# A change to a kernel

A Trainium2 kernel in Tile. Each change is traced through the code before it is run; then its result is given, and at the end why.

## The inputs

From the reference program:

~~~python
D_MODEL = 1024
BATCH = 1
SEQ = 2048
DEPTH = 1
CHUNK = 64
MEM_LEN = 256
FOX_HEADS = 8
FOX_HEAD_DIM = 64
FOX_WIDTH = FOX_HEADS * FOX_HEAD_DIM
POOL_WIDTH = D_MODEL - FOX_WIDTH
POOL_WINDOWS = (2, 4, 8, 16)
POOL_GROUPS = len(POOL_WINDOWS)
POOL_GROUP_DIM = POOL_WIDTH // POOL_GROUPS
IN_COLS = 3 * FOX_WIDTH + POOL_WIDTH + FOX_HEADS
MEM_HEADS = 4
MEM_HEAD_DIM = 128
MEM_WIDTH = MEM_HEADS * MEM_HEAD_DIM
D_FF = ((-(-8 * D_MODEL // 3) + 255) // 256) * 256
Q_BLOCK = 128
EPS = 1e-6
kernel_name = "fox_pool_hybrid_encoder"
_drawn_inputs = setup_inputs
def setup_inputs(seed: int = 0) -> dict:
    key = jax.random.key(seed)
    ks = jax.random.split(key, 24)
    f32 = jnp.float32
    D = D_MODEL
    def nrm(k, shape, fan_in):
        return jax.random.normal(k, shape, f32) * (fan_in ** -0.5)
    def gain(k, shape):
        return 1.0 + 0.05 * jax.random.normal(k, shape, f32)
    return {
        "x": jax.random.normal(ks[0], (BATCH, SEQ, D), f32),
        "mem": jax.random.normal(ks[1], (BATCH, MEM_LEN, D), f32),
        "g_mix": gain(ks[2], (DEPTH, D)),
        "w_in": nrm(ks[3], (DEPTH, D, IN_COLS), D),
        "b_forget": 3.0 + 0.5 * jax.random.normal(ks[4], (DEPTH, FOX_HEADS), f32),
        "g_q_fox": gain(ks[5], (DEPTH, FOX_HEAD_DIM)),
        "g_k_fox": gain(ks[6], (DEPTH, FOX_HEAD_DIM)),
        "w_pool": nrm(ks[7], (DEPTH, POOL_GROUPS, POOL_GROUP_DIM, POOL_GROUP_DIM), POOL_GROUP_DIM),
        "pool_scale": gain(ks[8], (DEPTH, POOL_WIDTH)),
        "w_out": nrm(ks[9], (DEPTH, D, D), D),
        "g_mem_q": gain(ks[10], (DEPTH, D)),
        "g_mem_kv": gain(ks[11], (DEPTH, D)),
        "w_mem_q": nrm(ks[12], (DEPTH, D, MEM_WIDTH), D),
        "w_mem_kv": nrm(ks[13], (DEPTH, D, 2 * MEM_WIDTH), D),
        "g_q_mem": gain(ks[14], (DEPTH, MEM_HEAD_DIM)),
        "g_k_mem": gain(ks[15], (DEPTH, MEM_HEAD_DIM)),
        "w_mem_out": nrm(ks[16], (DEPTH, MEM_WIDTH, D), MEM_WIDTH),
        "g_ffn": gain(ks[17], (DEPTH, D)),
        "w_gate_up": nrm(ks[18], (DEPTH, D, 2 * D_FF), D),
        "w_down": nrm(ks[19], (DEPTH, D_FF, D), D_FF),
    }
def setup_inputs(seed=0):
    import zlib
    import numpy as np
    out = dict(_drawn_inputs(seed))
    spreads = {}
    factors = {'g_q_fox': 6.075,
     'g_k_fox': 5.966,
     'g_mem_q': 8.0,
     'g_mem_kv': 8.0,
     'g_q_mem': 8.0,
     'g_k_mem': 8.0,
     'g_ffn': 8.0}
    for name, (base, spread) in spreads.items():
        noise = np.random.default_rng([zlib.crc32(name.encode()), seed]).standard_normal(out[name].shape)
        drawn = base * np.exp(spread * noise) if base else spread * noise
        out[name] = __import__('jax').numpy.asarray(drawn.astype(out[name].dtype))
    for name, factor in factors.items():
        out[name] = (out[name] * factor).astype(out[name].dtype)
    return out
~~~

## The kernel

This version passes the check below. Parts that the changes do not touch are left out, as marked.

~~~python
from contextlib import ExitStack
import concourse.bass as bass
import concourse.tile as tile
from concourse import mybir
from concourse.masks import make_identity
from concourse._compat import with_exitstack
F32 = mybir.dt.float32
F32R = mybir.dt.float32r
AF = mybir.ActivationFunctionType
ALU = mybir.AluOpType
AX = mybir.AxisListType
PSUM = bass.MemoryType.PSUM
DRAM = bass.MemoryType.DRAM
P = 128
S = 2048
D = 1024
KD = D // P
NT = S // P
# ... lines 19 to 25 left out
MW = MH * P
FF = 2816
NF = FF // P
# ... lines 29 to 33 left out
def block_kernel(ctx: ExitStack, tc: tile.TileContext, x, xT, memT, cols, rows, w_qkvf, w_p, w_pool, w_out,
                 w_mem_q, w_mem_kv, w_mem_out, w_gu, w_down, g_ffn_row, out):
    nc = tc.nc
    EN = mybir.EngineType
    in_order = lambda *more: tc.manual_schedule(engines={EN.PE, *more})
    act, dve, pool, pe, sp = nc.scalar, nc.vector, nc.gpsimd, nc.tensor, nc.sync
    def opened(stack, name, bufs=1, **kw):
# ... lines 41 to 43 left out
    def sub_hi(lo, src, hi, eng=None):
        (eng or dve).tensor_tensor(out=lo, in0=src, in1=f(hi), op=ALU.subtract)
    def mm3(ps, st, mv, first, last, goes_on=False):
        (sh, sl), (mh, ml) = st, mv
        pe.matmul(ps, lhsT=sh, rhs=mh, start=first, stop=False, skip_group_check=goes_on)
        pe.matmul(ps, lhsT=sh, rhs=ml, start=False, stop=False, skip_group_check=goes_on)
        pe.matmul(ps, lhsT=sl, rhs=mh, start=False, stop=last, skip_group_check=goes_on)
# ... lines 51 to 58 left out
    dr = opened(ctx, "dr", space=DRAM)
# ... lines 60 to 91 left out
    h2d = [dr.tile([P, D], F32, name=f"h2d{n}") for n in range(NT)]
    xTk = xT.rearrange("(k p) t -> p k t", p=P)
    B = 256
# ... lines 95 to 102 left out
    class Slots:
# ... lines 104 to 106 left out
        def take(self, dt):
            n = self.free.pop(0)
            return n, self.pl.tile(self.shape, dt, tag=f"{self.name}{n}", name=f"{self.name}{n}", bufs=1)
    xsl = Slots(xp, [P, 2, B], "xl", 9)
    xlow = []
    def x_load(b, src=xTk, qs=range(4)):
        while len(xlow) > 4:
            xsl.free.append(xlow.pop(0))
        tiles = []
# ... lines 116 to 120 left out
    def x_split(tiles, part=None, qs=range(4)):
        for q in qs:
# ... lines 123 to 125 left out
            if part is not None:
                sq = xp.tile([P, 2, B], F32, tag="xsq", name="xsq", bufs=2)[:] if q else part
                act.activation(sq, raw[:], AF.Square, scale=1.0 / 32.0)
                if q:
                    pool.tensor_tensor(out=part, in0=part, in1=sq, op=ALU.add)
            m, lo = xsl.take(F32R)
            sub_hi(lo[:], raw[:], hi[:])
            xsl.free.append(n)
            xlow.append(m)
            tiles[q] = hi, lo
    def x_part(tiles, k):
        return tuple(t_[:, k % 2] for t_ in tiles[k // 2])
    def x_parts(tiles):
        return tuple(zip(*(x_part(tiles, k) for k in range(KD))))
    def split_gain(hi, lo, raw, gain):
        act.activation(hi, raw, AF.Copy, scale=gain)
        dve.scalar_tensor_tensor(out=lo, in0=raw, scalar=gain, in1=f(hi), op0=ALU.mult, op1=ALU.subtract)
    def split(hi, lo, raw, gain=None, eng=None):
        if gain is None:
            act.copy(hi, raw)
            sub_hi(lo, raw, hi, eng)
        else:
            split_gain(hi, lo, raw, gain)
# ... lines 149 to 153 left out
    with ExitStack() as c0:
# ... lines 155 to 157 left out
        def token_sums(part):
            ssp = tpp.tile([P, 2], F32, tag="ss", name="ss", bufs=1)
            for j in range(2):
                for c in range(2):
                    pe.matmul(ssp[:, j:j + 1], lhsT=part[:, c, j * P:(j + 1) * P], rhs=ones[:, 0:1], start=c == 0,
# ... lines 163 to 170 left out
        first = in_order(EN.DVE, EN.Activation, EN.Pool, EN.SP)
        first.__enter__()
# ... lines 173 to 178 left out
        def load_kv(k):
            wk[k] = w_in_hi(k, F32)[:, :2 * MW]
            sp.dma_start(wk[k], w_mem_kv[k * P:(k + 1) * P, :])
        def split_kv(k):
            t_ = slab(k % 3, dt=F32R)
            hi, lo = t_[:, :2 * MW], t_[:, 2 * MW:]
            split(hi, lo, wk[k], g_mem_kv[:, k:k + 1])
            return hi, lo
        def load_w_in(k):
            n, raw = wsl.take(F32) if k < KD - 1 else (None, slab(3))
            w_raw[k] = n, raw[:, :QKVF]
            sp.dma_start(w_raw[k][1], w_qkvf[k * P:(k + 1) * P, :])
        def split_w_in(k):
            n, raw = w_raw[k]
            whi[k] = w_in_hi(k, F32R)
            wlo[k] = wsl.take(F32R)[1]
            split(whi[k][:], wlo[k][:], raw, g_mix[:, k:k + 1])
            wsl.free.append(n)
# ... lines 197 to 201 left out
        mpart = xp.tile([P, 2, B], F32, tag="part", name="part", bufs=1)
        mr = cst.tile([P, 2], F32, name="mr")
        for k in range(KD):
# ... lines 205 to 210 left out
            for m in range(2):
                ms_ = slice(m * P, (m + 1) * P)
                for a in range(2):
                    as_ = slice(a * MW, (a + 1) * MW)
                    mm3(kv[m][a][:], (mh[:, ms_], ml[:, ms_]), (wh[:, as_], wl[:, as_]), k == 0, k == KD - 1)
# ... lines 216 to 224 left out
            if k == 5:
                part = xp.tile([P, 2, B], F32, tag="part", name="part", bufs=1)
                x_split(xt, part[:])
# ... lines 228 to 232 left out
        mks, msk = ([zp.tile([P, MH, P], F32, tag="st", name="mks", bufs=4) for _ in range(2)] for _ in range(2))
# ... lines 234 to 236 left out
        for n in range(2, 4):
            sp.dma_start(mkvd[n], f(mkv[n]))
        kvs.close()
        def mem_key_norms():
            for m in range(2):
                act.activation(msk[m][:], mks[m][:], AF.Square)
                ms = zp.tile([P, MH], F32, tag="mkms", name="mkms", bufs=2)
                dve.tensor_reduce(out=ms[:], in_=msk[m][:], axis=AX.X, op=ALU.add)
# ... lines 245 to 248 left out
        def mem_keys():
            for m in range(2):
# ... lines 251 to 253 left out
                ms_ = slice(m * P, (m + 1) * P)
                split_gain(mkh[:, :, ms_], mkl[:, :, ms_], tp[:], gk_mem)
            for n in range(2):
                sp.dma_start(mkvd[n], f(mkv[n]))
        with ExitStack() as c1:
            zpp = opened(xstack, "zpp", space=PSUM)
            def project(i, j, hs, ls, ns, k_outer=False):
                zps = {n: zpp.tile([P, ZB], F32, tag="z", name="zps", bufs=4) for n in ns}
                ts = slice(j * P, (j + 1) * P)
                for k, n in ([(k, n) for k in range(KD) for n in ns] if k_outer else [(k, n) for n in ns for k in range(KD)]):
                    sl = slice(n * ZB, (n + 1) * ZB)
                    mm3(zps[n][:], (hs[k][:, ts], ls[k][:, ts]), (whi[k][:, sl], wlo[k][:, sl]), k == 0, k == KD - 1)
# ... lines 266 to 271 left out
            ssp = token_sums(part)
# ... lines 273 to 277 left out
            def normed_heads(i, z):
# ... lines 279 to 283 left out
                sp.dma_start(vd[:, :, i, :].rearrange("h p c -> p h c"), vq[:, :1024].rearrange("p (h c) -> p h c", h=H))
                dve.tensor_tensor(out=fl[:, :, i], in0=z[:, 1536:1544], in1=bfor, op=ALU.add)
# ... lines 286 to 289 left out
                dve.tensor_reduce(out=ms[:], in_=qf, axis=AX.X, op=ALU.add)
# ... lines 291 to 304 left out
            def to_heads(i, zr, qs):
                for q in qs:
# ... lines 307 to 312 left out
                    sp.dma_start(qkT[q][:, :, i * P:(i + 1) * P].rearrange("h p t -> p h t"), st[:])
            wp = opened(lstack, "wp")
            def project_p(hs, ls, zs, ks):
                per = NG // len(zs)
                for k, g in ([(k, g) for k in ks for g in range(NG)] if per == 1 else
                             [(k, g) for g in range(NG) for k in ks]):
                    mm3(zs[g // per][:, g % per], (wph[k][:, g * P:(g + 1) * P], wpl[k][:, g * P:(g + 1) * P]),
                        (hs[k], ls[k]), k == 0, k == KD - 1)
            def load_w_p(pl, k):
# ... lines 322 to 324 left out
                sp.dma_start(w_raw[k], w_p[k * P:(k + 1) * P, :])
            def split_w_p(k):
                split(wph[k][:], wpl[k][:], w_raw[k], g_mix[:, k:k + 1])
# ... lines 328 to 330 left out
            for b in range(NB):
                hs, ls = x_parts(xt)
                for j in range(2):
# ... lines 334 to 340 left out
                    else:
# ... lines 342 to 346 left out
                        if j == 0:
                            ssp = token_sums(part)
                        zps.update(project(i, j, hs, ls, range(1, 4)))
# ... lines 350 to 356 left out
                    if j == 0:
                        if b + 1 < NB:
                            part = xp.tile([P, 2, B], F32, tag="part", name="part", bufs=1)
                            x_split(xt, part[:])
# ... lines 361 to 365 left out
            zs = [zpp.tile([P, 2, B], F32, tag="z", name="zp", bufs=4) for _ in range(NG)]
            to_heads(NT - 2, zr, (3,))
# ... lines 368 to 377 left out
            to_heads(NT - 1, zr, range(4))
            first.__exit__(None, None, None)
    cdr = cd[:].rearrange("(h i) t -> h (i t)", h=H)
    def load_values(h):
        v = hp.tile([P, NT, P], F32R, tag="v", name="v", bufs=2)
        sp.dma_start(f(v[:]), vd[h])
        return v
    def load_head(h, pl, queue=sp):
# ... lines 386 to 393 left out
    with xstack:
        wq_ = opened(xstack, "wo_pool", side="right")
        pt = opened(xstack, "pt", side="right")
        def load_split(pl, src, name, eng=None):
            hi = pl.tile([P, 512], F32R, name=name + "h")
            lo = pl.tile([P, 512], F32R, name=name + "l")
            raw = zp.tile([P, 4, P], F32, tag="st", name="wr", bufs=4)
            sp.dma_start(raw[:] if len(src.shape) == 3 else raw[:].rearrange("p a c -> p (a c)"), src)
            split(hi[:], lo[:], raw[:].rearrange("p a c -> p (a c)"), eng=eng)
            return hi, lo
# ... lines 404 to 415 left out
        def windows(b, zs, rb, prev):
            pT = pt.tile([P, NG, HIS + B], F32, tag="pT", name="pT", bufs=2)
            if prev is None:
                pool.memset(pT[:, :, :HIS], 0.0)
            else:
                dve.tensor_copy(pT[:, :, :HIS], prev[:, :, B:B + HIS])
            per = NG // len(zs)
            for i, z in enumerate(zs):
# ... lines 424 to 427 left out
            for st in range(NG):
# ... lines 429 to 431 left out
                dve.tensor_tensor(out=nx[:, st:, lead:], in0=cur[:, st:, lead:],
                                   in1=cur[:, st:, lead - sh:HIS + B - sh], op=ALU.add)
                dve.scalar_tensor_tensor(out=mixed[:, st], in0=nx[:, st, HIS:], scalar=1.0 / (2 * sh),
                                         in1=pT[:, st, HIS:], op0=ALU.mult, op1=ALU.subtract)
                if b == 0:
                    dve.tensor_tensor(out=mixed[:, st, :HIS], in0=nx[:, st, HIS:2 * HIS], in1=pinv[:, st],
                                      op=ALU.mult)
                    dve.tensor_tensor(out=mixed[:, st, :HIS], in0=mixed[:, st, :HIS], in1=pT[:, st, HIS:2 * HIS],
                                      op=ALU.subtract)
# ... lines 441 to 446 left out
        def pooled(mxh, mxl):
            poh = pt.tile([P, NG, B], F32R, tag="poh", name="poh")
            pol = pt.tile([P, NG, B], F32R, tag="pol", name="pol")
            for i in range(2):
                op = zpp.tile([P, 2, B], F32, tag="z", name="op", bufs=4)
                for j in range(2):
                    g = 2 * i + j
                    mm3(op[:, j], (wph2[:, g], wpl2[:, g]), (mxh[:, g], mxl[:, g]), True, True)
# ... lines 455 to 458 left out
        def out_pool(b, poh, pol):
            for j in range(2):
                i = 2 * b + j
                ts = slice(j * P, (j + 1) * P)
                xr = pt.tile([P, D], F32, tag="xr", name="xr", bufs=4)
                sp.dma_start(xr[:], x[i * P:(i + 1) * P, :])
                for a in range(2):
                    ps = tpp.tile([P, 512], F32, tag="tp", name="oo", bufs=3)
                    for g in range(NG):
                        mm3(ps[:], (poh[:, g, ts], pol[:, g, ts]), (wop[g, a][0][:], wop[g, a][1][:]),
                            g == 0, g == NG - 1)
                    as_ = slice(a * 512, (a + 1) * 512)
                    dve.tensor_tensor(out=xr[:, as_], in0=ps[:], in1=xr[:, as_], op=ALU.add)
                pool.dma_start(h1d[i][:], xr[:])
        def cumulated():
            HN = H * NT
# ... lines 475 to 480 left out
            dve.scalar_tensor_tensor(out=e[:], in0=mn[:], scalar=2.0, in1=flv, op0=ALU.mult, op1=ALU.subtract)
            act.activation(e[:], e[:], AF.Exp)
            act.activation(e[:], e[:], AF.Ln, bias=ones[:, 0:1], scale=1.0)
            dve.tensor_tensor(out=e[:], in0=mn[:], in1=e[:], op=ALU.subtract)
            tots = pt.tile([P, H, NT], F32, name="tots")
            car = pt.tile([P, H, NT], F32, name="car")
# ... lines 487 to 490 left out
            for i in range(1, NT):
                pool.tensor_tensor(out=car[:, :, i:i + 1], in0=car[:, :, i - 1:i], in1=tots[:, :, i - 1:i], op=ALU.add)
            yield
            loc = tpp.tile([P, HN], F32, tag="ss", name="loc", bufs=1)
            pe.matmul(loc[:], lhsT=utri[:], rhs=e[:], start=True, stop=True)
            dve.tensor_tensor(out=e[:], in0=loc[:], in1=car[:].rearrange("p h i -> p (h i)"), op=ALU.add)
            yield
# ... lines 498 to 500 left out
            sp.dma_start(cd[:], mn[:])
            yield
        with in_order():
            prev, mxs, pos, cum = None, {}, {}, cumulated()
            for n in range(NB + 2):
                if n < NB:
# ... lines 507 to 509 left out
                    else:
                        zs = [zpp.tile([P, 2, B], F32, tag="z", name="zp", bufs=4) for _ in range(2)]
# ... lines 512 to 523 left out
                    if 1 <= n <= 3:
                        next(cum)
                    prev, *mxs[n] = windows(n, zs, rb, prev)
                if n == 5:
                    head0 = load_head(0, hpa)
                if n == NB:
                    lstack.close()
                    hp = opened(hps, "hp")
                    v0 = load_values(0)
                if n - 2 >= 0:
                    out_pool(n - 2, *pos.pop(n - 2))
                if 0 <= n - 1 < NB:
                    pos[n - 1] = pooled(*mxs.pop(n - 1))
# ... lines 537 to 545 left out
    def load_cat(i):
        c = hp.tile([P, NT, P], F32R, tag="v", name="v", bufs=2)
        cats[i] = c[:, :NG], c[:, NG:2 * NG], f(c[:, 2 * NG:3 * NG])
        sp.dma_start(cats[i][2], catT[i // 4][:, i % 4 * P:(i % 4 + 1) * P].rearrange("(k p) t -> p k t", p=P))
    def split_cat(i):
        hi, lo, raw = cats[i]
        dve.tensor_copy(hi, raw)
        sub_hi(lo, raw, hi)
    with ExitStack() as c0:
# ... lines 555 to 560 left out
        def later(n, fn):
            due.append([n, fn])
# ... lines 563 to 568 left out
        def score_items(unit):
# ... lines 570 to 574 left out
            for q in range(4):
# ... lines 576 to 578 left out
                unit["rows"].append(s)
                cm = hp.tile([P, 512], F32, tag="cm", name="cm", bufs=3)
                w_ = (q + 1) * P
                pool.affine_select(out=cm[:, :w_], in_=cb[:, 512 * b:512 * b + w_], pattern=[[-1, w_]],
                                   compare_op=ALU.is_ge, fill=BIG, base=q * P, channel_multiplier=1)
                mx = tpool.tile([P, 5], F32, tag="mx", name="mx", bufs=8)
                for c in range(b + 1):
                    w = min(512, n - 512 * c)
                    wn = max(256, w)
                    cs = slice(512 * c, 512 * c + w)
                    ps = sps.tile([P, 512], F32, tag="s", name="sps", bufs=3)
                    for a, kk in enumerate((kh, kl)):
                        pe.matmul(ps[:, :wn], lhsT=qs[:, i * P:(i + 1) * P], rhs=kk[:, 512 * c:512 * c + wn],
                                  start=(a == 0), stop=(a == 1))
                    dve.tensor_tensor_reduce(out=s[:, cs], in0=ps[:, :w], in1=(cm[:, :w] if c == b else cb[:, cs]),
                                             scale=1.0, scalar=BIG, op0=ALU.add, op1=ALU.min, accum_out=mx[:, c:c + 1])
                    if c == b:
                        ng = mx[:, 4:5] if b else mx[:, 0:1]
                        if b:
                            later(3, lambda mx=mx, ng=ng: dve.tensor_reduce(out=ng, in_=mx[:, :b + 1], axis=AX.X,
                                                                             op=ALU.min))
                        def expo(s=s, l=l, q=q, ng=ng, n=n, g=0):
                            w2 = min(1024, n - 1024 * g)
                            sl = slice(1024 * g, 1024 * g + w2)
# ... lines 603 to 606 left out
                    yield True
            later(EX + X2 + INV, lambda: inverse(unit))
        def inverse(unit):
# ... lines 610 to 612 left out
            pool.tensor_tensor(out=li[:], in0=l[:, :, 0], in1=l[:, :, 1], op=ALU.add)
            dve.reciprocal(li[:], li[:])
            sp.dma_start(ld[4 * h + b].rearrange("q t -> t q"), li[:])
            later(BACK, lambda: inverse_back(unit))
        def inverse_back(unit):
            h, b = unit["u"]
            unit["lb"] = lbs = tpool.tile([DH, 512], F32, tag="lbs", name="lbs", bufs=3)
            sp.dma_start(lbs[:], ld[4 * h + b].rearrange("q t -> (q t)").partition_broadcast(DH))
        def finish(unit, acc):
# ... lines 622 to 624 left out
            dve.tensor_tensor(out=fo[:], in0=acc[:DH, :], in1=fo[:], op=ALU.add)
# ... lines 626 to 631 left out
        def value_items(unit):
# ... lines 633 to 637 left out
            state = dict(n=0)
# ... lines 639 to 643 left out
            def step(flush=False):
# ... lines 645 to 649 left out
            for j in range(nk):
# ... lines 651 to 660 left out
                sl = slice(q0 * P, 512)
# ... lines 662 to 672 left out
                wait.append([lag, (j, qa, ph, pl)])
                step()
                yield True
            def drain():
                step(True)
# ... lines 678 to 680 left out
        units = [dict(u=(h, b)) for h in range(H) for b in range(NT // 4)]
# ... lines 682 to 685 left out
        def load_w_of():
            parts = halves(hpa)
            for n, (hi, lo) in enumerate(parts):
                wof[n // 2, n % 2] = hi, lo
                def load(n=n, hi=hi, lo=lo):
                    g, a = n // 2, n % 2
                    raw = spool.tile([P, 512], F32, tag="s0", name="wofr", bufs=4)
                    sp.dma_start(raw[:], w_out[g * P:(g + 1) * P, a * 512:(a + 1) * 512])
                    later(14, lambda: split(hi, lo, raw[:], eng=pool))
                later(4 + 4 * n, load)
        def load_w_q():
            parts = halves(hpb)
            for c in range(4):
                raw = spool.tile([P, 1024], F32, tag="s1", name="wqr", bufs=4)
                sp.dma_start(raw[:].rearrange("p (k c) -> p k c", k=2),
                             w_mem_q[c * 2 * P:(c + 1) * 2 * P, :].rearrange("(k p) c -> p k c", p=P))
                for n in range(2 * c, 2 * c + 2):
                    wq[n] = hi, lo = parts[n]
                    job = lambda hi=hi, lo=lo, n=n, v=raw[:, n % 2 * 512:(n % 2 + 1) * 512]: \
                          split(hi, lo, v, g_mem_q[:, n:n + 1])
                    if n < 2:
                        later(8 + 2 * n, job)
                    else:
                        rest.append(job)
        def all_scores():
            for un in units:
# ... lines 712 to 717 left out
                yield from score_items(un)
# ... lines 719 to 721 left out
        def all_values():
            for un in units:
                yield from value_items(un)
        with in_order(EN.DVE, EN.Activation):
            sg, vg = all_scores(), all_values()
            lead, more = 0, True
            while True:
                if more and lead < LEAD:
                    n = next(sg, None)
                    more = n is not None
                    lead += more
                else:
                    n = next(vg, None)
                    if n is None:
                        break
                    lead -= 1
                tick()
            while due:
                tick()
    def turn(bank, src, n, hi, lo, gain=None):
        for q in range(0, n, 4):
            tp = bank()
            for e_ in range(4):
                pe.transpose(tp[:, e_], src[:, q + e_], ident[:])
            if gain is None:
                act.copy(hi(q), tp[:])
                sub_hi(lo(q), tp[:], hi(q))
            else:
                act.activation(hi(q), tp[:], AF.Copy, scale=gain)
                dve.scalar_tensor_tensor(out=lo(q), in0=tp[:], scalar=gain, in1=f(hi(q)), op0=ALU.mult,
                                         op1=ALU.subtract)
    FT = 512
# ... lines 754 to 759 stand in the diff
        n = SLABS.index(op)
        hi, lo = (slab(2 * (n % 2) + c, (hpa, hpb)[n // 2], F32R) for c in range(2))
        ops[op] = [(hi[:, j * FT:(j + 1) * FT], lo[:, j * FT:(j + 1) * FT]) for j in range(4)]
    def token_ops(ps_, j, raw, sums, names, eng=dve):
        x = dict(zip(("x11", "x12", "x21", "x22"), raw))
        for n, nm in enumerate(("x11", "x12", "x21", "x22")):
            sp.dma_start(x[nm], hTd[2 * ps_ + n // 2][j + 4 * (n % 2)])
        tt = lambda o, p_, q_, op, e_=dve: e_.tensor_tensor(out=o, in0=p_, in1=q_, op=op)
        put = lambda nm, v: split(*ops[nm][j], v) if nm in names else None
        put("x11", x["x11"])
        put("x12", x["x12"])
        s1, s2 = sums
        tt(s1, x["x21"], x["x22"], ALU.add)
        tt(s2, s1, x["x11"], ALU.subtract)
        put("s2", s2)
        put("s1", s1)
        put("x22", x["x22"])
        tt(x["x21"], x["x11"], x["x21"], ALU.subtract, eng)
        tt(x["x12"], x["x12"], s2, ALU.subtract, eng)
        for nm, v in (("s3", x["x21"]), ("s4", x["x12"])):
            if nm in names:
                put(nm, v)
            else:
                pool.dma_start(late_d[nm][j][:], v)
    LATE = 4
    def turn_normed(i, q, hn, tp):
        for e_ in range(4):
            pe.transpose(tp[:, e_], hn[:, e_ * P:(e_ + 1) * P], ident[:])
        st = hp.tile([P, 4, P], F32, tag="cm", name="hst", bufs=3)
        dve.tensor_tensor(out=st[:], in0=tp[:], in1=gffn[:, q:q + 4].unsqueeze(2).to_broadcast([P, 4, P]), op=ALU.mult)
        pool.dma_start(hTd[i // 4][q:q + 4, :, i % 4 * P:(i % 4 + 1) * P].rearrange("k p t -> p k t"), st[:])
    def raw_in_v(j):
        v = hp.tile([P, 4, FT], F32, tag="v", name="xraw", bufs=2)
        return [v[:, n] for n in range(4)], [hp.tile([P, FT], F32, tag="cm", name="xsum", bufs=3)[:] for _ in range(2)]
    with ExitStack() as c0:
# ... lines 795 to 799 left out
        def h1t(i):
            h1 = tk.tile([P, D], F32, tag="h1", name="h1", bufs=6)
            sp.dma_start(h1[:], h1d[i][:])
            return h1
        h1s = {}
        def load_tile(i):
            h1s[i] = h1t(i)
            for c in (i, i + 1):
                if c < NT and c not in cats:
                    load_cat(c)
                    split_cat(c)
        def out_fox(i, a):
            h1, (hi, lo, _) = h1s[i], cats[i]
            ps = bigp.tile([P, 512], F32, tag="mm", name="mmps", bufs=2)
            for g in range(NG):
                mm3(ps[:], (hi[:, g], lo[:, g]), wof[g, a], g == 0, g == NG - 1)
            as_ = slice(a * 512, (a + 1) * 512)
            dve.tensor_tensor(out=h1[:, as_], in0=ps[:], in1=h1[:, as_], op=ALU.add)
        def transposed(src, n, hi, lo, gain=None):
            turn(lambda: bigp.tile([P, 4, P], F32, tag="tp", name="tp2", bufs=2), src, n, hi, lo, gain)
# ... lines 820 to 830 left out
        def query_norm(r, hTh, hTl):
            ps = bigp.tile([P, 512], F32, tag="mm", name="mmps", bufs=2)
            for k in range(KD):
                mm3(ps[:], (hTh[:, k], hTl[:, k]), wq[k], k == 0, k == KD - 1)
            mq = hp.tile([P, MH, P], F32, tag="cm", name="mq", bufs=3)
            act.activation(mq[:].rearrange("p h d -> p (h d)"), ps[:], AF.Copy, scale=r[:])
            sq = hp.tile([P, MH, P], F32, tag="cm", name="mqsq", bufs=3)
            act.activation(sq[:], mq[:], AF.Square)
            ms4 = tk.tile([P, MH], F32, tag="ms4", name="ms4", bufs=2)
            dve.tensor_reduce(out=ms4[:], in_=sq[:], axis=AX.X, op=ALU.add)
# ... lines 841 to 849 left out
        def softmax(mqh, mql):
            sc = bigp.tile([P, MH, MEM], F32, tag="sc", name="scps", bufs=1)
            for h in range(MH):
                mm3(sc[:, h], (mqh[:, h], mql[:, h]), (mkh[:, h], mkl[:, h]), True, True)
            ng = tk.tile([P, MH], F32, tag="ng4", name="ng4", bufs=2)
            dve.tensor_reduce(out=ng[:], in_=sc[:], axis=AX.X, op=ALU.max, negate=True)
# ... lines 856 to 862 left out
        def weights_tm(pm, pTh, pTl, j):
            ts = slice(j * P, (j + 1) * P)
            transposed(pm[:].rearrange("p h (m t) -> p (h m) t", m=2), 2 * MH,
                       lambda q: pTh[:].rearrange("p h m t -> p (h m) t")[:, q:q + 4, ts],
                       lambda q: pTl[:].rearrange("p h m t -> p (h m) t")[:, q:q + 4, ts])
        def mem_values(pTh, pTl):
            moh = tk.tile([P, MH, B], F32R, tag="moh", name="moh", bufs=1)
            mol = tk.tile([P, MH, B], F32R, tag="mol", name="mol", bufs=1)
            for h2 in range(2):
                mo = bigp.tile([P, 2, B], F32, tag="mo", name="mops", bufs=2)
                for e_ in range(2):
                    h = 2 * h2 + e_
                    hs_ = slice(h * P, (h + 1) * P)
                    for m in range(2):
                        mm3(mo[:, e_], (mvh[:, m, hs_], mvl[:, m, hs_]), (pTh[:, h, m], pTl[:, h, m]), m == 0, m == 1)
# ... lines 878 to 880 left out
        def mem_out(i, h1, mo, a):
            ts = slice((i % 2) * P, (i % 2 + 1) * P)
            as_ = slice(a * 512, (a + 1) * 512)
            ps = bigp.tile([P, 512], F32, tag="mm", name="mmps", bufs=2)
            for k in range(MH):
                mm3(ps[:], (mo[0][:, k, ts], mo[1][:, k, ts]), (wm[k, a][0][:], wm[k, a][1][:]),
                    k == 0, k == MH - 1)
            dve.tensor_tensor(out=h1[:, as_], in0=ps[:], in1=h1[:, as_], op=ALU.add)
            if a == 1:
                pool.dma_start(h2d[i][:], h1[:])
                if i >= NT - LATE:
# ... lines 892 to 900 left out
        def ffn_turn(i):
            hn = hns.pop(i)
            for q in range(0, KD, 4):
                turn_normed(i, q, hn[:, q * P:(q + 4) * P], bigp.tile([P, 4, P], F32, tag="tp", name="tp2", bufs=2))
        with in_order(EN.SP):
            qd, mqd, qtd, pmd, pts, mod = {}, {}, {}, {}, {}, {}
            for n in range(2):
# ... lines 908 to 910 left out
                if n == 0:
                    for job in rest:
                        job()
# ... lines 914 to 918 left out
            for n in range(NT + 1):
                if n < NT:
                    mqd[n] = query_norm(*qd.pop(n))
                if n - 5 in hns and n < NT:
# ... lines 923 to 925 left out
                if i < NT and i not in h1s:
# ... lines 927 to 930 left out
                if n < 2:
                    for e_ in range(2 * n, 2 * n + 2):
                        sp.dma_start(f(mkv[e_][:]), mkvd[e_])
                elif n < 4:
                    for h in range(2 * n - 4, 2 * n - 2):
                        for a in range(2):
                            wm[h, a] = hi, lo = [w4.tile([P, 512], F32R, name=f"wm{h}{a}{c}") for c in "hl"]
                            raw = hp.tile([P, 512], F32, tag="cm", name="wmr", bufs=3)
                            sp.dma_start(raw[:], w_mem_out[h * P:(h + 1) * P, a * 512:(a + 1) * 512])
                            split(hi[:], lo[:], raw[:])
                i = n - 3
                if i % 2 == 1 and 0 <= i < NT:
                    mod[i // 2] = mem_values(*pts.pop(i // 2))
                i = n - 1
                if 0 <= i < NT:
                    pmd[i] = softmax(*qtd.pop(i))
                i = n - 2
                if 0 <= i < NT:
                    if i % 2 == 0:
                        pts[i // 2] = [tk.tile([P, MH, 2, B], F32R, tag=t, name=t, bufs=1) for t in ("pTh", "pTl")]
                    weights_tm(pmd.pop(i), *pts[i // 2], i % 2)
                i = n - 4
                if ahead:
                    out_fox(n + 2, 0)
                elif i < NT:
                    mem_out(i, h1s[i], mod[i // 2], 0)
                if n + 1 < NT:
                    qd[n + 1] = query(h1s[n + 1])
                if ahead:
                    out_fox(n + 2, 1)
                elif i < NT:
                    mem_out(i, h1s.pop(i), mod[i // 2], 1)
                if n < NT:
                    qtd[n] = query_t(mqd.pop(n))
                if n == NT - 1:
                    for op in SLABS:
                        slab_op(op)
                for j in range(max(0, 2 * (n - NT + 1)), 2 * (n - NT + 2)):
                    token_ops(0, j, *raw_in_v(j), SLABS, pool)
            out_mem = lambda i, a: mem_out(i, h1s[i], mod[i // 2], a)
            out_mem(NT - 3, 0)
            weights_tm(pmd.pop(NT - 1), *pts[NT // 2 - 1], 1)
            out_mem(NT - 3, 1)
            ffn_turn(NT - 5)
            mod[NT // 2 - 1] = mem_values(*pts.pop(NT // 2 - 1))
            for i in range(NT - 2, NT):
                for a in range(2):
                    out_mem(i, a)
# ... lines 979 to 997 stand in the diff
            for a, hv in enumerate(halves):
                sp.dma_start(hv, h2d[i][:, a * FT:(a + 1) * FT])
                act.activation(bank(6 + a), hv, AF.Square, scale=1.0 / 32.0, accum_out=ms[:, a:a + 1])
            pool.tensor_tensor(out=ms[:, 0:1], in0=ms[:, 0:1], in1=ms[:, 1:2], op=ALU.add)
            r = fb.tile([P, 1], F32, tag="fr", name="fr", bufs=2)
            rsqrt(r[:], ms[:, 0:1])
            for hv in halves:
                act.activation(hv, hv, AF.Copy, scale=r[:])
            def turns_():
                for a, hv in enumerate(halves):
# ... lines 1008 to 1014 stand in the diff
            sp.dma_start(raw[:], w_gu[t].rearrange("p (k a c) -> p k a c", k=KD, a=2))
            b = {(kh, a): raw[:, 4 * kh:4 * kh + 4, a] for kh in range(2) for a in range(2)}
            quad = lambda v: v.rearrange("p (k c) -> p k c", k=4)
            sum_ = lambda n: quad(hp.tile([P, FT], F32, tag="cm", name=n, bufs=3)[:])
            w = {}
            def put(nm, v):
                w[nm] = hi, lo = word(), word()
                split(quad(hi), quad(lo), v)
            sub = lambda o, p_, q_: dve.tensor_tensor(out=o, in0=p_, in1=q_, op=ALU.subtract)
            put("b11", b[0, 0])
            put("b21", b[1, 0])
            t1 = sum_("t1")
            sub(t1, b[0, 1], b[0, 0])
            t2 = sum_("t2")
            sub(t2, b[1, 1], t1)
            put("t2", t2)
# ... lines 1031 to 1076 stand in the diff
                    act.copy(cur["s2"], a)
                    product(b, w["t1"], "s1", True)
                    product(a, w["t3"], "s3", False)
                    cur["s3"] = temp("s3")
# ... lines 1081 to 1136 stand in the diff
    col = lambda v, n: v.reshape(n, P).T
    pinv = np.zeros((NG, 16), np.float32)
    for g in range(NG):
        w = 2 << g
        pinv[g] = np.float32(1.0) / np.minimum(np.arange(16) + 1, w).astype(np.float32)
    w_in = a["w_in"][0]
    gu = a["w_gate_up"][0].reshape(KD, P, 2, NF, P)
    wd = a["w_down"][0]
    cols = [col(a["g_mix"][0], 8), col(a["g_mem_q"][0], 8), col(a["g_mem_kv"][0], 8),
            col(a["pool_scale"][0], 4), col(a["g_q_mem"][0], 1), col(a["g_k_mem"][0], 1), np.zeros((P, 2), np.float32)]
    rows = [a["g_q_fox"][0], a["g_k_fox"][0], a["b_forget"][0], pinv.reshape(-1)]
    arr = {
        "x": a["x"][0], "xT": a["x"][0].T, "memT": a["mem"][0].T,
        "cols": np.concatenate(cols, axis=1), "rows": np.concatenate(rows),
        "w_qkvf": np.concatenate([w_in[:, :3 * FOXW], w_in[:, 3 * FOXW + POOLW:]], axis=1),
        "w_p": w_in[:, 3 * FOXW:3 * FOXW + POOLW],
        "w_pool": a["w_pool"][0], "w_out": a["w_out"][0], "w_mem_q": a["w_mem_q"][0],
        "w_mem_kv": a["w_mem_kv"][0], "w_mem_out": a["w_mem_out"][0],
        "w_gu": gu.transpose(3, 1, 0, 2, 4).reshape(NF, P, KD * 2 * P),
        "w_down": wd.reshape(FF, 2, 512).transpose(1, 0, 2),
        "g_ffn_row": a["g_ffn"][0],
    }
    return {k: np.ascontiguousarray(v) for k, v in arr.items()}
def kernel(**inputs):
    import concourse.bacc as _bacc
    from concourse.bass_utils import run_bass_kernel_spmd as _run
    nc = _bacc.Bacc("TRN2", target_bir_lowering=False, num_devices=1)
    arrays, args = {}, []
    for name, a in _laid_out(inputs).items():
        arrays[f"in_{name}_dram"] = a
        args.append(nc.dram_tensor(f"in_{name}_dram", a.shape, mybir.dt.from_np(a.dtype), kind="ExternalInput").ap())
    args.append(nc.dram_tensor("out_0_dram", (S, D), F32, kind="ExternalOutput").ap())
# ... lines 1169 to 1172 left out
~~~

## The check

Each version is built for the chip and then run in the instruction-level simulator with its race detector on. The run must end, and the outputs must be finite and agree with the reference within bounds. A version can fail by a data race, a semaphore race, a deadlock, NaN or inf, wrong values, a read of memory that it has not written, or a refusal by the build. The simulator fills memory that was never written with NaN and refuses most reads of bytes that still belong to an earlier tile. Tile gives a tile its slot at its first write; tiles of one tag take their slots in the order in which the code first writes them, while other ready work may be reordered; a deadlock over slots is found when the kernel is built. The race detector takes semaphore waits and drains, with what follows from them, as order. Queue order serves between TensorE's matmuls and transposes, except in the row-tile case below; on another engine it does not order a compute instruction's write after an earlier compute instruction's read, whatever the distance. It also counts as data races, when nothing orders them, two engines on one PSUM bank and 32-partition quadrant, reads included; two matmuls from different row tiles of one tiling mode into one bank and quadrant; and two Pool instructions in which different Q7 cores both read or both write the same 16 partitions, the cores being counted from each operand's start partition. A wait on an engine's compute instruction covers its earlier compute instructions. Most reads of SBUF or PSUM bytes last written under another tensor's name are refused, padding included.

## Change 1, to the kernel above

~~~diff
--- before.py
+++ after.py
@@ -754,6 +754,10 @@
     hTd = [dr.tile([KD, P, FT], F32, name=f"hTd{n}") for n in range(S // FT)]
     actd = [[dr.tile([P, FT], F32, name=f"act{t}b{n}") for n in range(S // FT)] for t in range(NF)]
     SLABS = ("x11", "x12", "s2", "s1")
+    NK = NF // 2
+    wsum = [{f"t{n}": dr.tile([P, FT], F32, name=f"wt{n}k{k}") for n in range(1, 5)} for k in range(NK)]
+    act_sum = [[{f"s{n}": dr.tile([P, FT], F32, name=f"as{n}k{k}p{p_}") for n in range(1, 5)} for k in range(NK)]
+               for p_ in range(2)]
     late_d = {op: [dr.tile([P, FT], F32, name=f"{op}d{j}") for j in range(4)] for op in ("s3", "s4")}
     ops = {}
     def slab_op(op):
@@ -979,19 +983,22 @@
     with hps, ExitStack() as c0:
         fb = opened(c0, "ffb")
         fps = opened(c0, "fps", space=PSUM)
-        word = lambda: fb.tile([P, FT], F32R, tag="w", name="fw", bufs=28)[:]
-        temp = lambda n: fb.tile([P, FT], F32, tag="t", name=n, bufs=7)[:]
+        word = lambda: fb.tile([P, FT], F32R, tag="w", name="fw", bufs=16)[:]
+        temp = lambda n: fb.tile([P, FT], F32, tag="t", name=n, bufs=14)[:]
         bank = lambda n: fps.tile([P, FT], F32, tag=f"bk{n}", name=f"bk{n}", bufs=1)[:]
         OPS = ("x11", "x12", "s2", "s1", "s3", "s4", "x22")
         def late_ops():
             for op in OPS[4:]:
                 ops[op] = [tuple(fb.tile([P, FT], F32R, tag=f"{op}{c}{j}", name=f"{op}{c}{j}", bufs=1)[:]
                                  for c in "hl") for j in range(4)]
+        def load_late(op):
+            late_raw[op] = [temp("xr") for _ in range(4)]
+            for j in range(4):
+                sp.dma_start(late_raw[op][j], hTd[1][j + 4] if op == "x22" else late_d[op][j][:])
         def put_late(op):
             for j in range(4):
-                raw = temp("xr")
-                sp.dma_start(raw, hTd[1][j + 4] if op == "x22" else late_d[op][j][:])
-                split(*ops[op][j], raw)
+                split(*ops[op][j], late_raw[op][j])
+        late_raw = {}
         def late_tile(i):
             halves = [temp("h2") for _ in range(2)]
             ms = fb.tile([P, 2], F32, tag="fms", name="fms", bufs=2)
@@ -1008,7 +1015,8 @@
                     turn_normed(i, 4 * a, hv, bank(6 + a).rearrange("p (k t) -> p k t", k=4))
             return turns_
         def raw_in_t(j):
-            return [temp("xr") for _ in range(4)], [hp.tile([P, FT], F32, tag="cm", name="xsum", bufs=3)[:]
+            raw = fb.tile([P, 4, FT], F32, tag="wd", name="xraw", bufs=1)
+            return [raw[:, n] for n in range(4)], [hp.tile([P, FT], F32, tag="cm", name="xsum", bufs=3)[:]
                                                     for _ in range(2)]
         def weight_ops(t):
             raw = hp.tile([P, KD, 2, P], F32, tag="v", name="graw", bufs=2)
@@ -1031,46 +1039,79 @@
             put("t1", t1)
             sub(b[0, 1], b[1, 1], b[0, 1])
             put("t3", b[0, 1])
-            put("b22", b[1, 1])
             t4 = sum_("t4")
             sub(t4, b[1, 0], t2)
             put("t4", t4)
+            put("b22", b[1, 1])
             return w
+        def down_sums(k):
+            raw = fb.tile([P, 4, FT], F32, tag="wd", name="wdr", bufs=1)
+            for c in range(2):
+                sp.dma_start(raw[:, 2 * c:2 * c + 2],
+                             w_down[:, (2 * k + c) * P:(2 * k + c + 1) * P, :].rearrange("a p c -> p a c"))
+            b11, b12, b21, b22 = (raw[:, n] for n in range(4))
+            sub = lambda o, p_, q_: pool.tensor_tensor(out=o, in0=p_, in1=q_, op=ALU.subtract)
+            t3 = temp("t3")
+            sub(t3, b22, b12)
+            sub(b12, b12, b11)
+            sub(b22, b22, b12)
+            sub(b21, b21, b22)
+            for nm, v in (("t3", t3), ("t1", b12), ("t2", b22), ("t4", b21)):
+                pool.dma_start(wsum[k][nm][:], v)
+        def act_sums(ps_, k, blocks, names):
+            to = lambda nm: act_sum[ps_][k][nm]
+            for nm in names:
+                p_, q_, op = dict(s3=("a11", "a21", ALU.subtract), s1=("a21", "a22", ALU.add),
+                                  s2=("s1", "a11", ALU.subtract), s4=("a12", "s2", ALU.subtract))[nm]
+                blocks[nm] = temp(nm)
+                pool.tensor_tensor(out=blocks[nm], in0=blocks[p_], in1=blocks[q_], op=op)
+                pool.dma_start(to(nm)[:], blocks[nm])
         def product(ps, wop, xop, first):
             for j in range(4):
                 cs = slice(j * P, (j + 1) * P)
                 mm3(ps, (wop[0][:, cs], wop[1][:, cs]), ops_now[xop][j], first and j == 0, j == 3, not first)
-        def gate_up(ps_, between):
+        def gate_up(ps_, between, follow, turned=0):
             prev = None
+            blocks = {}
             for t in range(NF + 1):
                 cur = None
                 if t < NF:
-                    if (t, 0) in between:
-                        between[t, 0]()
+                    for job in between.get((t, 0), ()):
+                        job()
                     w = weight_ops(t)
-                    if (t, 1) in between:
-                        between[t, 1]()
-                    a, b, c = (bank(3 * (t % 2) + n) for n in range(3))
+                    for job in between.get((t, 1), ()):
+                        job()
+                    a, b, c = (bank(3 * ((t + turned) % 2) + n) for n in range(3))
                     cur = dict(t=t, w=w, a=a, b=b)
                     product(a, w["b11"], "x11", True)
                     s1 = temp("s1")
                     act.copy(s1, a)
+                else:
+                    next(follow)
                 if prev:
+                    k, odd = divmod(prev["t"], 2)
                     product(prev["a"], prev["w"]["t4"], "x22", False)
                     g1 = temp("g1")
                     act.activation(g1, prev["a"], AF.Silu)
                     dve.tensor_tensor(out=prev["s3"], in0=prev["s3"], in1=g1, op=ALU.mult)
+                    blocks["a22" if odd else "a21"] = prev["s3"]
                     pool.dma_start(actd[prev["t"]][2 * ps_ + 1][:], prev["s3"])
+                    if odd:
+                        act_sums(ps_, k, blocks, ("s1", "s2"))
                 if cur:
                     product(c, w["b21"], "x12", True)
                     dve.tensor_tensor(out=s1, in0=c, in1=s1, op=ALU.add)
                     act.activation(s1, s1, AF.Silu)
                     cur["s1"] = s1
+                else:
+                    next(follow)
                 if prev:
                     product(prev["b"], prev["w"]["b22"], "s4", False)
                     dve.tensor_tensor(out=prev["s2"], in0=prev["b"], in1=prev["s2"], op=ALU.add)
                     dve.tensor_tensor(out=prev["s2"], in0=prev["s2"], in1=prev["s1"], op=ALU.mult)
+                    blocks["a12" if odd else "a11"] = prev["s2"]
                     pool.dma_start(actd[prev["t"]][2 * ps_][:], prev["s2"])
+                    act_sums(ps_, k, blocks, ("s4",) if odd else ("s3",))
                 if cur:
                     product(a, w["t2"], "s2", False)
                     cur["s2"] = temp("s2")
@@ -1081,56 +1122,90 @@
                     act.copy(cur["s3"], a)
                     dve.tensor_tensor(out=cur["s3"], in0=b, in1=cur["s3"], op=ALU.add)
                 prev = cur
-        def down(n, between):
-            ps = [bank(m) for m in range(8)]
-            ws, os_ = {}, {}
-            def part(t, j, a):
-                xh, xl, w = ws[t]
-                ts = slice(j * P, (j + 1) * P)
-                mm3(ps[2 * j + a], (xh[:, ts], xl[:, ts]), w[a], t == 0, t == NF - 1)
-            for t in range(NF):
-                if t in between:
-                    between[t]()
-                raw = hp.tile([P, 4, FT], F32, tag="v", name="draw", bufs=2)
-                sp.dma_start(raw[:, :2], w_down[:, t * P:(t + 1) * P, :].rearrange("a p c -> p a c"))
-                sp.dma_start(raw[:, 2], actd[t][n][:])
-                tiles = [(word(), word()) for _ in range(3)]
-                for (hi, lo), m in zip(tiles, (2, 0, 1)):
-                    split(hi, lo, raw[:, m])
-                ws[t] = (*tiles[0], tiles[1:])
-                if t < NF - TAIL:
-                    for j in range(4):
-                        for a in range(2):
-                            part(t, j, a)
-            for j in range(4):
-                i = 4 * n + j
-                for a in range(2):
-                    as_ = slice(a * 512, (a + 1) * 512)
+        def down(ps_, between):
+            X, Y = ((0, 1, 2, 6), (3, 4, 5, 7))[::1 if ps_ == 0 else -1]
+            wd = lambda a, odd: lambda k: w_down[a, (2 * k + odd) * P:(2 * k + odd + 1) * P, :]
+            ad = lambda half, odd: lambda k: actd[2 * k + odd][2 * ps_ + half][:]
+            ws = lambda nm: lambda k: wsum[k][nm][:]
+            as_ = lambda nm: lambda k: act_sum[ps_][k][nm][:]
+            products = ((ad(0, 0), wd(0, 0), X, True, "11"), (ad(0, 1), wd(0, 1), Y, True, "11"),
+                        (as_("s2"), ws("t2"), X, False, "12"), (as_("s1"), ws("t1"), Y, True, "22"),
+                        (as_("s3"), ws("t3"), X, False, "22"), (as_("s4"), wd(1, 1), Y, False, "12"),
+                        (ad(1, 1), ws("t4"), X, False, "21"))
+            outs = {}
+            step, raw = 0, None
+            for n, (xs, wsrc, banks, begins, to) in enumerate(products):
+                ps = [bank(m) for m in banks] if begins else held[banks]
+                if begins:
+                    held = {**(held if n else {}), banks: ps}
+                last = n == len(products) - 1
+                place = lambda j: (slice((4 * (2 * ps_ + int(to[0]) - 1) + j) * P, (4 * (2 * ps_ + int(to[0]) - 1) + j + 1) * P),
+                                   slice((int(to[1]) - 1) * FT, int(to[1]) * FT))
+                def part(j, k, x, w):
+                    mm3(ps[j], (x[0][:, j * P:(j + 1) * P], x[1][:, j * P:(j + 1) * P]), w,
+                        begins and k == 0, k == NK - 1, not begins)
+                def residual(j):
                     o = temp("o")
-                    sp.dma_start(o, h2d[i][:, as_])
-                    for t in range(NF - TAIL, NF):
-                        part(t, j, a)
-                    dve.tensor_tensor(out=o, in0=ps[2 * j + a], in1=o, op=ALU.add)
-                    pool.dma_start(out[i * P:(i + 1) * P, as_], o)
+                    rows_, cs = place(j)
+                    sp.dma_start(o, h2d[rows_.start // P][:, cs])
+                    return o
+                def take(j, fresh):
+                    o = outs[to][j]
+                    dve.tensor_tensor(out=o, in0=ps[j], in1=o, op=ALU.add)
+                    if not fresh or to == "21":
+                        rows_, cs = place(j)
+                        pool.dma_start(out[rows_, cs], o)
+                fresh = to not in outs
+                kept = {}
+                for k in range(NK):
+                    for job in between.get(step, ()):
+                        job()
+                    if step % 2 == 0:
+                        raw = hp.tile([P, 4, FT], F32, tag="v", name="draw", bufs=2)
+                    m = 2 * (step % 2)
+                    x, w = (word(), word()), (word(), word())
+                    sp.dma_start(raw[:, m], xs(k))
+                    sp.dma_start(raw[:, m + 1], wsrc(k))
+                    split(*x, raw[:, m])
+                    split(*w, raw[:, m + 1])
+                    if fresh and k == NK - 3:
+                        outs[to] = [residual(j) for j in range(4)]
+                    if last and k >= NK - TAIL:
+                        kept[k] = x, w
+                    else:
+                        for j in range(4):
+                            part(j, k, x, w)
+                    step += 1
+                    if not last or k < NK - 1:
+                        yield
+                for j in range(4):
+                    for k, (x, w) in kept.items():
+                        part(j, k, x, w)
+                    take(j, fresh)
+            yield
         TAIL = 3
         with in_order(EN.SP):
             late_ops()
             turns = {}
-            first = {(0, 1): lambda: (put_late("s3"), put_late("x22")), (1, 1): lambda: put_late("s4")}
+            early = {(0, 1): [lambda: [load_late(op) for op in ("s3", "x22", "s4")], lambda: put_late("s3"),
+                               lambda: put_late("x22")], (1, 1): [lambda: put_late("s4")]}
             for n in range(LATE):
-                first[4 + 2 * n, 1] = lambda n=n: turns.update({n: late_tile(NT - LATE + n)})
-                first[5 + 2 * n, 1] = lambda n=n: turns.pop(n)()
+                early[4 + 2 * n, 1] = [lambda n=n: turns.update({n: late_tile(NT - LATE + n)})]
+                early[5 + 2 * n, 1] = [lambda n=n: turns.pop(n)()]
+            for k in range(NK):
+                early.setdefault((2 * k + 1, 0), []).append(lambda k=k: down_sums(k))
+            def next_ops(j):
+                if j == 0:
+                    for op in SLABS:
+                        slab_op(op)
+                    late_ops()
+                token_ops(1, j, *raw_in_t(j), OPS)
             for ps_ in range(2):
                 ops_now = dict(ops)
-                gate_up(ps_, first if ps_ == 0 else {})
-                def next_ops(j):
-                    if j == 0:
-                        for op in SLABS:
-                            slab_op(op)
-                        late_ops()
-                    token_ops(1, j, *raw_in_t(j), OPS)
-                down(2 * ps_, {})
-                down(2 * ps_ + 1, {3 + 4 * j: (lambda j=j: next_ops(j)) for j in range(4)} if ps_ == 0 else {})
+                after = down(ps_, {20 + 14 * j: [lambda j=j: next_ops(j)] for j in range(4)} if ps_ == 0 else {})
+                gate_up(ps_, early if ps_ == 0 else {}, after, ps_)
+                for _ in after:
+                    pass
 def _laid_out(inp):
     import numpy as np
     a = {k: np.asarray(v) for k, v in inp.items()}
~~~

### Trace

1. The hunks, in the diff's order.
 - DRAM tiles: `wsum[k]["t1".."t4"]` and `act_sum[ps_][k]["s1".."s4"]`, each [P, FT]; `NK` = 11.
 - Pool `fb`: tag "w" 28 -> 16 slots, tag "t" 7 -> 14. `load_late` is split from `put_late`.
 - `raw_in_t`: one [P, 4, FT] tile, tag "wd", one slot.
 - `weight_ops`: `put("b22")` moves after `put("t4")`.
 - New `down_sums` (Pool arithmetic and Pool DMAs) and `act_sums`.
 - `gate_up`: job lists, `turned` bank parity, `next(follow)` twice at t = 22, and `blocks`.
 - `down`: a generator of seven products of 11 steps over bank sets X and Y, with `outs` temps.
 - The driver: `early`, `next_ops`, `after`.

2. Space. A [P, 512] fp32 tile takes 2 KiB per partition. Before: 28 + 7 = 35 slots, 70 KiB. After: 16 + 14 slots plus 8 KiB for "wd" is 68 KiB. The pool shrinks, so this closes. The PSUM tags are still bk0..bk7.

3. Words in `gate_up`. `weight_ops` writes 7 pairs, 14 words, in the order b11, b21, t2, t1, t3, t4, b22. With 16 slots, words 0 and 1 of trip t come 16 words after b22 of trip t-2, read in trip t-1. Words 2..11 come 16 words after b11..t3 of t-1, also read by then. Words 12 and 13 (b22 of t) come 16 words after t4 of t-1, which is read in trip t by `product(prev["a"], prev["w"]["t4"], "x22", False)`. Can that product wait on b22 of t? In PE order the only product of trip t before it is `product(a, w["b11"], "x11", True)`, and of the words it needs b11 alone. ACT and DVE are not held to code order here. There is no cycle.

4. Temps in `gate_up`. At (0, 1) twelve "xr" tiles are loaded; s1 and s2 make 14, and the first trip's s3 takes a slot that `put_late("s3")` has read. Longest steady life: a11, the s2 temp of even t. After it come s3, t3, s1, g1, sum s3, s2, s3, perhaps two h2 halves, s1, g1, sum s1, sum s2: 13 tiles. The fourteenth is sum s4, and the last read of a11 is sum s2, issued before it. This closes exactly at 14.

5. Who writes the DRAM sums? `down_sums(k)` runs at (2k+1, 0) of pass 0 only, k = 0..10, so all of `wsum` is written before product 3. `act_sums` takes a21 and a22 from `prev["s3"]`, a11 and a12 from `prev["s2"]`. For prev t = 0 it gives s3 = a11 - a21. For prev t = 1 it gives s1, s2, then s4 = a12 - s2. Prev t = 21 is handled at t = 22, in time for product 3 at step 22. The Pool operands are all SBUF, and Pool never touches PSUM. The DRAM tiles carry Tile's dependencies.

6. Late operands. `early[(0, 1)]` loads all twelve raws, then splits s3 and x22; s3 is first used in trip 0, x22 in trip 1. `put_late("s4")` at (1, 1) precedes the s4 product of trip 1. `ops_now = dict(ops)` follows `late_ops()`. Closed.

7. Banks at the hand-over. In pass 0, t = 21 has parity 1, banks 3..5; the first two down steps use X = (0, 1, 2, 6), of which 0, 1 and 2 were last held by t = 20. Y is taken only at step 11. In pass 1, `turned` = 1 puts t = 21 on banks 0..2 and X is (3, 4, 5, 7). Pass 1's t = 0 uses 3..5, left by product 6; t = 1 uses 0..2 after the reads of product 7. No ordering gap appears.

8. Accumulation. Product 1 starts X with `begins and k == 0`. Products 3, 5 and 7 have start False on X. The DVE read between them leaves the bits alone: the Trainium skill's PSUM page says only TensorE instructions change `has_written` and allows a synchronised read of a partial sum. Y starts at product 2, starts again at product 4, and product 6 adds onto it. Each accumulator has its own bank, so one start cannot clear another's bits.

9. Slots in `down`. Four words a step; the tail keeps 3 steps, 12 of 16. Steps 0 and 1 come while t4 and b22 of t = 21 wait. Step 0 finds slots free by then, since b22 of t = 20 and b11 of t = 21 are already read. Step 1 comes after the t4 product. `outs` peaks at 8 temps ("12" with "22"). `next_ops` at steps 20, 34, 48 and 62 uses "wd" and "cm", and rewrites slabs whose pass 0 readers are all issued before. Closed.

10. Do the seven products make the right sum? With even and odd ff tiles as the inner halves, A11 is `ad(0, 0)`, A12 `ad(0, 1)`, A22 `ad(1, 1)`. `wd(a, odd)` reads `w_down[a, (2 * k + odd) * P:...]`: B11 = `wd(0, 0)`, B12 = `wd(1, 0)`, B21 = `wd(0, 1)`, B22 = `wd(1, 1)`. `down_sums` has raw 0..3 = b11, b12, b21, b22, giving t1 = b12 - b11, t2 = b22 - t1, t3 = b22 - b12, t4 = b21 - t2.
 - "12": (a11·b11 + s2·t2) from X, then (s1·t1 + s4·b22) from Y. Right.
 - "22": s1·t1 from Y, then (a11·b11 + s2·t2 + s3·t3) from X. Right.
 - "21": X plus a22·t4, with t4 sign-flipped so that it adds. Right.
 - "11": must be a11·b11 + a12·b21.

11. The second entry is `(ad(0, 1), wd(0, 0), Y, True, "11")`. Its activation is `actd[2k+1][2*ps_]`, the odd ff tile. Its weight is `w_down[0, 2k*P:(2k+1)*P]`, the even ff tile. For k = 0, tile 1's activations meet rows 0..127 instead of 128..255; for k = 10, tile 21 meets the rows of tile 20. Could another line supply a12·b21 to "11"? `take` adds only products 1 and 2 there, and `wd(0, 1)` occurs nowhere. The only b21 in `down` is inside t4, which goes to "21".

12. Size of the error. Output columns 0..511 of token tiles 0..3 (pass 0) and 8..11 (pass 1) hold a12·b11 in place of a12·b21. The blocks are independent random weights, so about half of the FFN contribution there is unrelated to the reference, and g_ffn is scaled by 8, so that contribution is not small. Everything is finite, written and of legal shape.

13. Weighing. Space, slots, bank hand-over and producers all close, so the run should build and end. The wrong weight block in product 2 is certain on every schedule and is the only fault found. The forecast is finite but wrong values in the first column half of token blocks 0 and 2.

Verdict before the run: it gives wrong values (chance of passing: 2 in 100).

### Result

The version passed the check.

## Why change 1 passed

A near version deadlocked:

~~~text
DeadlockException: Deadlock detected!
Tile draw_24196 (needed by I-24201, InstDMACopy from kernel.py::1167) is waiting for a slot of tag 'v' of pool 'hp' (bufs=2); all of that tag's slots are held by draw_24106, draw_24151.
Tile bk0_24017 (needed by I-24032, InstMatmult from kernel.py::48) is waiting for a slot of tag 'bk0' (without tag= or offset=, a tile's tag is its name) of pool 'fps' (bufs=1); all of that tag's slots are held by bk0_23911.
[cut]
~~~

From that version to this one:

~~~diff
--- before.py
+++ after.py
@@ -1124,5 +1124,5 @@
                 prev = cur
         def down(ps_, between):
-            X, Y = (0, 1, 2, 6), (3, 4, 5, 7)
+            X, Y = ((0, 1, 2, 6), (3, 4, 5, 7))[::1 if ps_ == 0 else -1]
             wd = lambda a, odd: lambda k: w_down[a, (2 * k + odd) * P:(2 * k + odd + 1) * P, :]
             ad = lambda half, odd: lambda k: actd[2 * k + odd][2 * ps_ + half][:]
~~~

The break could most easily come at t = 22 of pass 1. There `next(follow)` issues the first `down` step ahead of `product(prev["a"], prev["w"]["t4"], "x22", False)`, and PE keeps code order under `in_order`. Each `bk` tag has one slot, so that step must not want a bank which t = 21 still needs.

With `turned` = 1, (21 + 1) % 2 = 0 puts t = 21 on banks 0, 1, 2. The line `X, Y = ((0, 1, 2, 6), (3, 4, 5, 7))[::1 if ps_ == 0 else -1]` gives pass 1 X = (3, 4, 5, 7). Those three gate_up banks were last used by t = 20. Pass 0 has t = 21 on 3, 4, 5 and X = (0, 1, 2, 6).

The near version kept X = (0, 1, 2, 6) in both passes, and only pass 1 differs. Its message has a matmul waiting for `bk0`, held by `bk0_23911`, likely `prev["a"]` of t = 21, whose last product stands later on PE. The two held `draw` tiles likely follow from that stall. The deciding rule, one slot per tag against PE order, comes from the code and the message.

The algebra holds too: product 2 is `(ad(0, 1), wd(0, 1), Y, True, "11")`, a12·b21.

On a chip. No chip run of this version is shown, and a pass in the simulator leaves that open.

The trace in hindsight. Step 11 went wrong. It quotes the second product as `(ad(0, 1), wd(0, 0), Y, True, "11")` and says that `wd(0, 1)` occurs nowhere. The printed entry is `(ad(0, 1), wd(0, 1), Y, True, "11")`. With `wd(a, odd)` this reads `w_down[0, (2 * k + 1) * P:(2 * k + 2) * P, :]`: rows 128..255 for k = 0, the rows that belong to odd tile 1. Rereading the tuple would have removed the fault.

Step 12 and the forecast of wrong values in step 13 rest on that misquotation and fall with it; step 13's finding that space, slots, bank hand-over and producers close stands. Step 10's algebra for "12", "22" and "21" is right, and "11" is right as well.

Step 7 had the deciding place and its banks right, with the correct X for each pass, but did not state the wait that the flip avoids. The counts recheck: 68 KiB in step 2, 14 words a trip against 16 slots in step 3, 13 temps after a11 in step 4, 12 kept words and 8 `outs` temps in step 9.

To carry over. When a following phase is interleaved ahead of the last products of the previous one on single-slot PSUM tags, work out the last trip's banks for each pass against the banks the new phase takes first. Before calling an operand table wrong, compare the quoted entry with the printed one character by character.
